# A change to a kernel

A Trainium2 kernel in raw Bass. Each change is traced through the code before it is run; then its result is given, and at the end why.

## The inputs

From the reference program:

~~~python
D_MODEL = 1024
BATCH = 1
SEQ = 512
DEPTH = 2
GRID_W = 64
CTX_LEN = 256
EPS = 1e-6
NEG = -1e30
Q_BLOCK = 128
ROPE_DIM = 64
ROPE_THETA = 10000.0
A_HEADS = 8
A_KV_HEADS = 2
A_HEAD_DIM = ROPE_DIM
A_WINDOW = 128
B_HEADS = 4
B_HEAD_DIM = ROPE_DIM
C_HEADS = 4
C_Q_RANK = 256
C_KV_RANK = 128
C_NOPE_DIM = 128
C_ROPE_DIM = ROPE_DIM
C_V_DIM = 128
D_HEADS = 8
D_HEAD_DIM = 64
D_WIN_ROWS = 8
D_WIN_COLS = 16
MIX_EVEN = A_HEADS * A_HEAD_DIM + B_HEADS * 2 * B_HEAD_DIM
MIX_ODD = C_HEADS * C_V_DIM + D_HEADS * D_HEAD_DIM
EVEN_SPLITS = (A_HEADS * A_HEAD_DIM, A_KV_HEADS * A_HEAD_DIM, A_KV_HEADS * A_HEAD_DIM, B_HEADS * 2 * B_HEAD_DIM, B_HEADS * 2 * B_HEAD_DIM, B_HEADS * 2 * B_HEAD_DIM, MIX_EVEN)
ODD_SPLITS = (C_Q_RANK, C_KV_RANK, C_ROPE_DIM, D_HEADS * D_HEAD_DIM, D_HEADS * D_HEAD_DIM, D_HEADS * D_HEAD_DIM, MIX_ODD)
IN_EVEN = sum(EVEN_SPLITS)
IN_ODD = sum(ODD_SPLITS)
HEAD_DIM = 64
LRU_WIDTH = 512
LRU_BLOCKS = 8
LRU_BLOCK = LRU_WIDTH // LRU_BLOCKS
def setup_inputs(seed=0):
    out = dict(first_inputs(seed))
    for name, value in second_inputs(seed + 1).items():
        if name != "x":
            out[name + "_2"] = value
    return out
def setup_inputs(seed=0):
    import zlib
    import numpy as np
    out = dict(_drawn_inputs(seed))
    spreads = {}
    factors = {'ev_norm_g': 6.452,
     'ev_b_ada': 2.707,
     'ev_a_sink': 8.0,
     'ev_b_lambda': 8.0,
     'ev_b_subln_g': 7.434,
     'od_norm_g': 8.0,
     'od_b_ada': 4.064,
     'od_c_q_norm_g': 8.0,
     'od_c_kv_norm_g': 8.0,
     'od_d_rpb': 8.0,
     'l0_norm_mix_2': 3.319,
     'l0_norm_ffn_2': 4.245,
     'l0_mod_b_2': 3.597,
     'l0_conv_b_2': 8.0,
     'l0_lru_ba_2': 8.0,
     'l0_lru_bx_2': 8.0,
     'l0_cmp_pe_k_2': 8.0,
     'l0_cmp_w1_k_2': 4.308,
     'l0_cmp_w2_k_2': 4.307,
     'l1_norm_mix_2': 5.349,
     'l1_norm_ffn_2': 4.345,
     'l1_mod_b_2': 5.687}
    for name, (base, spread) in spreads.items():
        noise = np.random.default_rng([zlib.crc32(name.encode()), seed]).standard_normal(out[name].shape)
        drawn = base * np.exp(spread * noise) if base else spread * noise
        out[name] = jnp.asarray(drawn.astype(out[name].dtype))
    for name, factor in factors.items():
        out[name] = (out[name] * factor).astype(out[name].dtype)
    return out
~~~

## The kernel

This version passes the check below. Parts that the changes do not touch are left out, as marked.

~~~python
from contextlib import ExitStack
import numpy as np
import concourse.bass as bass
from concourse import mybir
F32 = mybir.dt.float32
F32R = mybir.dt.float32r
ALU = mybir.AluOpType
ACT = mybir.ActivationFunctionType
AXX = mybir.AxisListType.X
NEG = -1e30
LOW = -3e38
EPS = 1e-6
LAM_INIT = 0.2
NRING = 4
NADA = 2
NEARLY = 15
SPLIT = ("l0_in1", "l0_in2", "l0_in3", "l0_gts", "l1_vw", "l1_in", "l0_gu", "l0_wd", "l1_gu", "l1_wd")
# ... lines 18 to 20 left out
    at = 0
# ... lines 22 to 29 left out
C_ID, C_ONE, C_COS, C_SIN, C_MA, C_CMP, C_DM, C_ROT, C_VALID = 0, 128, 256, 768, 1280, 1920, 2044, 2108, 2236
# ... lines 31 to 35 left out
        self.at = {}
# ... lines 37 to 41 left out
    def wait_ge(self, signal, event):
        if self.eng is None:
            return
        value = event if isinstance(event, int) else signal.at[event]
        if self.met.get(id(signal), 0) < value:
            self.met[id(signal)] = value
            self.eng.wait_ge(signal.sem, value)
    def then_inc(self, signal, event=None, by=1):
        signal.n += by
        if event is not None:
            signal.at[event] = signal.n
        if self.eng is not None:
            self.last.then_inc(signal.sem, by)
        return signal.n
    def matmul(self, out, lhsT, rhs, start, stop):
        if self.eng is not None:
            self.last = self.eng.matmul(out, lhsT, rhs, start=start, stop=stop, skip_group_check=True)
        return self
# ... lines 60 to 63 left out
    def activation(self, out, in_, func, bias=0.0, scale=1.0, accum=None):
        if self.eng is not None and accum is None:
            self.last = self.eng.activation(out, in_, func, bias=bias, scale=scale)
        elif self.eng is not None:
            self.last = self.eng.activation(out, in_, func, bias=bias, scale=scale, accum_out=accum)
        return self
    def tensor_tensor(self, out, a, b, op):
        if self.eng is not None:
            self.last = self.eng.tensor_tensor(out, a, b, op)
        return self
    def tensor_scalar(self, out, a, s1, s2, op0, op1=None):
        if self.eng is not None and op1 is None:
            self.last = self.eng.tensor_scalar(out, a, s1, None, op0)
        elif self.eng is not None:
            self.last = self.eng.tensor_scalar(out, a, s1, s2, op0, op1)
        return self
# ... lines 80 to 83 left out
    def tensor_copy(self, out, a):
        if self.eng is not None:
            self.last = self.eng.tensor_copy(out, a)
        return self
# ... lines 88 to 121 left out
class Cursor:
# ... lines 123 to 128 stand in the diff
                         ("od_kvb", 1, 1024), ("od_in2", 10, 2048), ("od_out", 4, 2048), ("l0_in1", 6, 2048),
                         ("l0_cw1", 2, 2048), ("l0_cw2", 1, 160), ("l0_in2", 1, 2048), ("l0_lru", 1, 1024),
                         ("l0_in3", 3, 2048),
# ... lines 132 to 138 stand in the diff
FIRST = {}
# ... lines 140 to 146 stand in the diff
    if _is_split(_i):
# ... lines 148 to 153 left out
    loads, steps, after = [], [], {}
# ... lines 155 to 186 left out
LOC, ALLT = ((0, 512),), ((0, 512), (512, 256))
def program(nc, A, out_d):
    ctx = ExitStack()
    with ctx:
        def sb(name, n):
            return ctx.enter_context(nc.sbuf_tensor(name, [128, n], F32))
# ... lines 193 to 199 left out
        H, Hr = sb2("H", 6144)
# ... lines 201 to 203 left out
        WK, WKr = sb2("WK", 7680)
        ACC = sb("ACC", 1024)
# ... lines 206 to 212 stand in the diff
        act_value, act_exp = signal("act_value"), signal("act_exp")
        dve_value, dve_mod, dve_max, dve_probs = (
            signal(n) for n in ("dve_value", "dve_mod", "dve_max", "dve_probs"))
        pool_value = signal("pool_value")
# ... lines 217 to 221 left out
        ring_in = [signal(f"ring_in{i}") for i in range(NRING)]
# ... lines 223 to 225 left out
        rpb_in = [signal(f"rpb_in{i}") for i in range(6)]
# ... lines 227 to 230 left out
        where = {}
# ... lines 232 to 237 left out
        sm_at = [0]
# ... lines 239 to 245 stand in the diff
            assert i + n <= m
# ... lines 247 to 278 left out
        def Ht(k, a=0, b=768):
            return H[:, k * 768 + a:k * 768 + b]
        def wide(st):
            return st in ("ev", "od")
        def Hh(st, k, a=0, b=512):
            s = 768 if wide(st) else 512
            return Hr[:, k * s + a:k * s + b]
        def Hl(st, k, a=0, b=512, h=Hr, x=Xr, g=GBr, w=WKr):
            if wide(st):
                return g[:, 10752 + k * 768 + a:10752 + k * 768 + b] if k < 7 else w[:, 6144 + a:6144 + b]
            if k < 4:
                return h[:, 4096 + k * 512 + a:4096 + k * 512 + b]
            return x[:, 2048 + k * 512 + a:2048 + k * 512 + b]
# ... lines 292 to 295 left out
        def Bg(a, b):
            return GB[:, 6144 + a:6144 + b]
        def bank(i, a=0, b=512):
            return PS[:, i * 512 + a:i * 512 + b]
        def half(ap, h):
            return ap[64 * h:64 * h + 64, :]
# ... lines 302 to 307 left out
        def ring_view(i, k):
            s, n = i % NRING, PLAN[i][2]
            return RING[:, s * 2048:s * 2048 + n].rearrange("p (k n) -> p k n", k=k)
# ... lines 311 to 362 left out
        def PT_at(u, i, a, b):
            return WK[:, 4608 + (u % 2) * 1536 + i * 128 + a:4608 + (u % 2) * 1536 + i * 128 + b]
        qa, ka, va = (lambda t, a, b: Bg(t * 768 + a, t * 768 + b)), (lambda a, b: Bg(3072 + a, 3072 + b)), 3840
        def units_a():
            units = []
            for t in range(4):
                for n in range(4):
# ... lines 370 to 374 left out
                    pv = []
# ... lines 376 to 381 left out
                    units.append(dict(
                        **pairs_of(lambda h, t=t, n=n: half(qa(t, n * 128, n * 128 + 128), h),
                                   lambda k0, w: ka(k0, k0 + w), pieces),
                        nk=c1 - c0, c0=c0, masks=[[(0, c1 - c0, maskA[:, c0:c1])]] * 2, scale=1.0, sink=2 * t,
# ... lines 386 to 396 stand in the diff
        kb = lambda t, a, b: Bg(3072 + t * 768 + a, 3072 + t * 768 + b)
        vb = 6144
# ... lines 399 to 405 stand in the diff
                               Bg(vb + (k0 // 128 + z) * 512 + t * 128, vb + (k0 // 128 + z) * 512 + (t + 1) * 128),
                               bank(ob, n * 128, n * 128 + 128)) for col, k0, w in kl for z in range(w // 128)]
                        units.append(dict(
                            **pairs_of(lambda h, t=t, n=n, s0=s0: half(qb(t, s0 + n * 128, s0 + n * 128 + 128), h),
                                       lambda k0, w, t=t: kb(t, k0, k0 + w), kl),
                            nk=nk, masks=[None] * 2, scale=1.0, pv=pv, diff=True, ob=ob, first=True, last=True,
# ... lines 412 to 421 left out
        def units_m():
            units = []
            for h in range(4):
                ob = 6 + h % 2
                for n in range(4):
                    heads = [[(k0, w, [(qn(h, n * 128, n * 128 + 128), kn(h, k0, k0 + w)), (None, kr(k0, k0 + w))])
                              for k0, w in ((0, 512), (512, 256))]]
                    pv = [(0, z * 128, 128, Bg(vm + z * 512 + h * 128, vm + z * 512 + (h + 1) * 128),
                           bank(ob, n * 128, n * 128 + 128)) for z in range(6)]
                    units.append(dict(heads=heads, halves=[h % 2],
                                      q=[half(qr(h // 2, n * 128, n * 128 + 128), h % 2)],
                                      nk=768, masks=[None], scale=192.0 ** -0.5, pv=pv, ob=ob, first=True, last=True,
# ... lines 434 to 442 stand in the diff
        zero256 = maskA[:, 128:384]
        def units_n():
            units = []
            for t in range(4):
                ob = 6 + t % 2
                for n in range(4):
                    pv = [(h, z * 128, 128,
# ... lines 450 to 452 left out
                    units.append(dict(
                        **pairs_of(lambda h, t=t, n=n: half(qd(t, n * 128, n * 128 + 128), h),
                                   lambda k0, w, t=t: kd(t, k0, k0 + w), [(0, 0, 512), (512, 512, 256)]),
                        nk=768, masks=[[(0, 512, EX(2 * t + h)[:, s:s + 512]), (512, 768, zero256)] for h in range(2)],
# ... lines 457 to 506 left out
        def units_d():
            units = []
            for t in range(8):
                ob = 6 + t % 2
                for n in range(4):
                    nk = (n + 1) * 128
                    m = [(0, nk, maskA[:, 512:640] if n == 0 else MB(n))]
                    pv = [(h, z * 128, 128, Bg(v1 + z * 128 + h * 64, v1 + z * 128 + h * 64 + 64),
                           half(bank(ob, n * 128, n * 128 + 128), h)) for h in range(2) for z in range(n + 1)]
                    units.append(dict(**pairs_of(lambda h, t=t, n=n: half(q1(t, n * 128, n * 128 + 128), h),
                                                 lambda k0, w: kk(k0, k0 + w), [(0, 0, nk)]),
                                      nk=nk, masks=[m, m], scale=0.125, pv=pv, first=True, last=True, ob=ob,
                                      done=(t, 0, 512) if n == 3 else None))
            return seated(units, "D")
        UNITS = {"A": units_a(), "B": units_b(), "M": units_m(), "N": units_n(), "S": units_s(), "D": units_d()}
# ... lines 522 to 526 left out
            return WKr[:, 4608 + z % 2 * 1024:5120 + z % 2 * 1024]
# ... lines 528 to 537 stand in the diff
        def at_htmp(u):
            return B_DONE.index(u) % 2 * 1024
        def diff_steps(i):
            return [(u, step) for u in B_DONE for step in (0, 1) if i == u + 5 + step]
        def on_act(tag, t, s0):
            return tag == "q1" or (t + s0 // 512 + (tag == "ki")) % 2 == 0
# ... lines 544 to 565 left out
        def tensor(pe):
# ... lines 567 to 569 left out
            def next_bank(event, by):
                turn["at"] += 1
                b = turn["set"][turn["at"] % len(turn["set"])]
                take_bank(b, by)
                where[event] = b
                return b
            def take_bank(b, by):
                for s, event in emptied[b]:
                    pe.wait_ge(s, event)
                emptied[b] = by
            def ada(n):
                for _ in range(n):
                    if cur.i == len(ADA_STEPS) or not ada_step():
                        break
# ... lines 584 to 616 left out
            def wait_h(st, k, gi):
# ... lines 618 to 624 stand in the diff
                pe_product.at["chunk", i] = pe_product.n
            def fm_split(st, i, m, tag, t, by, segs=LOC, then=None):
                Wh, Wl = split_weights(i, 8)
                c = slice(m * 128, (m + 1) * 128)
                for gi, (s0, n) in enumerate(segs):
                    b = next_bank(("p", tag, t, s0), by(s0))
                    for k in range(8):
                        pe.wait_ge(rest_signal(i), ("rest", i, k // 4))
# ... lines 633 to 675 left out
            def copied(tag, t, s0):
                return [(act_value if on_act(tag, t, s0) else dve_value, ("e", tag, t, s0))]
            def roped(tag, t):
                return lambda s0: [(act_value, ("raw", tag, t))] if s0 == 0 else copied(tag, t, s0)
            def rotate(tag, t, s0):
# ... lines 681 to 683 left out
                pe.wait_ge(act_value, ("raw", tag, t))
# ... lines 685 to 687 left out
            def gated(tag, t):
                return lambda s0: [(dve_value, ("e", tag, t, s0))]
# ... lines 690 to 704 left out
                            pe.then_inc(pe_scores, ("scores", tag, u, h))
# ... lines 706 to 712 stand in the diff
                        pe.transpose(bank(b, j * 128, (j + 1) * 128)[0:kw, :], P_at(u, h, col, col + kw), ident)
                    pe.then_inc(pe_flipped, ("flip", tag, u, gi))
                    if gi == 1:
                        yield
            def products(tag, u, U):
# ... lines 718 to 722 left out
                if U["first"]:
                    take_bank(U["ob"], [])
# ... lines 725 to 737 stand in the diff
                for i in range(n + 6):
                    if i < n:
# ... lines 740 to 745 stand in the diff
                        products(tag, i - 3, units[i - 3])
# ... lines 747 to 749 left out
            def sum_squares(key, srcs, n, by):
# ... lines 751 to 756 left out
                pe.then_inc(pe_product, ("sq", key))
# ... lines 758 to 831 left out
            for j in range(2):
# ... lines 833 to 836 left out
                chunk_done(j)
# ... lines 838 to 849 stand in the diff
            close(of_pe, "att A")
# ... lines 851 to 866 stand in the diff
                for at, step in diff_steps(i):
                    t, s0, n = UNITS["B"][at]["done"]
                    sq = H[:, at_htmp(at) + 512:at_htmp(at) + 512 + n]
                    if step == 0:
                        sum_squares(("B", at), [(sq, act_value, ("o2", "B", at))], n, [(dve_value, ("rs", ("B", at)))])
                    else:
                        spread(("B", at), sq, n, [(dve_value, ("sub", "B", at))])
            attention("B", sub_norms)
# ... lines 875 to 1084 left out
        def scalar(act):
            cur = Cursor()
            def ada(n):
                for _ in range(n):
                    if cur.i == len(ADA_STEPS) or not ada_step():
                        break
# ... lines 1091 to 1109 left out
            def round_chunk(i):
                if i in split or not _is_split(i):
                    return
                split.add(i)
                act.wait_ge(ring_in[i % NRING], ("ring", i))
                if SPLIT_BEFORE[i] is not None:
                    act.wait_ge(pe_product, ("chunk", SPLIT_BEFORE[i]))
                for h, (w, hi, lo) in enumerate(split_views(i)):
                    act.activation(hi, w, ACT.Copy).then_inc(act_value, ("round", i, h))
# ... lines 1119 to 1147 left out
            def tanh_gate(tag, t, segs):
                for s0, n in segs:
                    act.wait_ge(pe_product, ("p", tag, t, s0))
                    act.activation(dest(tag, t, s0, n), product(tag, t, s0, n), ACT.Tanh, scale=0.5)
                    act.then_inc(act_value, ("tanh", tag, t, s0))
            def exps(tag, u, U):
                nk, sm = U["nk"], sms[u % 4]
                for h in range(len(U["heads"])):
                    nm, su, e0 = sm[:, 2 + h:3 + h], sm[:, 4 + h:5 + h], sm[:, 6 + h:7 + h]
                    if U["masks"][h] is None:
                        at = U["sb"][h] * 512 + U["c0"]
                        src = PS[:, at:at + nk]
                        if u > 2:
                            act.wait_ge(pe_flipped, ("flip", tag, u - 3, len(UNITS[tag][u - 3]["groups"]) - 1))
                    else:
                        src = P_at(u, h, 0, nk)
                    act.wait_ge(dve_max, ("max", tag, u, h))
                    act.activation(P_at(u, h, 0, nk), src, ACT.Exp, bias=nm,
                                   scale=-1.0 if negated(tag, U) else U["scale"], accum=su)
# ... lines 1167 to 1171 left out
            def turned(tag, u, U):
# ... lines 1173 to 1180 stand in the diff
                                   ACT.Copy)
                    act.then_inc(act_value, ("pt", tag, u, gi))
# ... lines 1183 to 1188 stand in the diff
                        extra(i)
# ... lines 1190 to 1193 left out
            def take_out(tag, u, U):
                t, s0, s1 = U["done"]
                if t % 2 == 0:
                    act.wait_ge(pe_attended, ("attended", tag, u))
                    act.activation(Gt(t, s0, s1), bank(U["ob"]), ACT.Copy).then_inc(act_value, ("o", tag, u))
# ... lines 1199 to 1235 left out
            for key in ("c", "cc", "c2"):
                act.activation(cond_th[key], vec(key, 0, 8), ACT.Tanh, scale=0.5).then_inc(act_value, ("cond", key))
# ... lines 1238 to 1242 left out
                norm_tile("ev", t, x_in, "x")
# ... lines 1244 to 1247 left out
            for j in range(2):
                round_chunk(j)
                round_chunk(j + 1)
                since(act, "norm ev")
                for m in range(2):
                    rope("qa", 2 * j + m, ALLT)
                    ada(2)
            round_chunk(3)
# ... lines 1256 to 1282 stand in the diff
                t, s0, n = U["done"]
                o = H[:, at_htmp(u):at_htmp(u) + n]
                act.wait_ge(pe_attended, ("attended", tag, u))
                if B_DONE.index(u) > 1:
                    act.wait_ge(dve_value, ("y", tag, B_DONE[B_DONE.index(u) - 2]))
                k = act.activation(o, bank(U["ob"], 0, n), ACT.Copy).then_inc(act_value, ("o", tag, u))
                act.wait_ge(act_value, k)
                act.activation(H[:, at_htmp(u) + 512:at_htmp(u) + 512 + n], o, ACT.Square)
                act.then_inc(act_value, ("o2", tag, u))
            attention("B", None, diff_out)
            ada_until(ADA_AFTER["ev", 5])
            close(of_act, "att B")
            since(act, "att B")
# ... lines 1296 to 1312 left out
            for k in range(2):
                act.wait_ge(act_value if on_act("cq", k, 0) else dve_value, ("e", "cq", k, 0))
                act.activation(sqw(k, 0, 512), cq(k, 0, 512), ACT.Square).then_inc(act_value, ("o2", "cq", k))
# ... lines 1316 to 1504 left out
        def vector(dve):
            cur = Cursor()
            def own(k):
                dve.wait_ge(dve_value, k)
            def ada(n):
                for _ in range(n):
                    if cur.i == len(ADA_STEPS) or not ada_step():
                        break
# ... lines 1513 to 1561 left out
            def rest(i):
                if i in split or not _is_split(i) or rest_on_pool(i):
                    return
                split.add(i)
                for h, (w, hi, lo) in enumerate(split_views(i)):
                    dve.wait_ge(act_value, ("round", i, h))
                    dve.tensor_tensor(lo, w, hi, ALU.subtract).then_inc(dve_value, ("rest", i, h))
# ... lines 1569 to 1612 left out
            def copied(tag, t, s0):
                return act_value if on_act(tag, t, s0) else dve_value
# ... lines 1615 to 1624 left out
            def gate(tag, t, segs):
                for s0, n in segs:
                    d = dest(tag, t, s0, n)
                    dve.wait_ge(act_value, ("tanh", tag, t, s0))
                    dve.scalar_tensor_tensor(d, d, 1.0, product(tag, t, s0, n), ALU.add, ALU.mult)
                    dve.then_inc(dve_value, ("e", tag, t, s0))
# ... lines 1631 to 1647 left out
                            dve.tensor_tensor_reduce(P_at(u, h, a0, a1), S[:, a0:a1], mask, -U["scale"], init, ALU.add,
                                                     ALU.min, nm)
# ... lines 1650 to 1656 left out
                        k = dve.tensor_scalar(nm, m, -U["scale"], None, ALU.mult).then_inc(dve_max)
# ... lines 1658 to 1661 left out
            def weigh(tag, u, U):
# ... lines 1663 to 1672 left out
                if U["gate"] is not None:
                    dve.wait_ge(dve_probs, dve.tensor_tensor(r, r, U["gate"], ALU.mult).then_inc(dve_probs))
                if U["valid"]:
                    k = dve.tensor_scalar(r, r, CN[:, C_VALID:C_VALID + 1], None, ALU.mult).then_inc(dve_probs)
# ... lines 1677 to 1690 left out
            def attention(tag, extra=None):
                units, n = UNITS[tag], len(UNITS[tag])
# ... lines 1693 to 1720 stand in the diff
                t, s0, s1 = U["done"]
                dve.wait_ge(pe_attended, ("attended", tag, u))
# ... lines 1723 to 1729 left out
            def diagonal(key, sq, n, div):
# ... lines 1731 to 1735 left out
                dve.wait_ge(pe_product, ("sq", key))
                dve.tensor_scalar(r, bank(where["sq", key], 0, nt), 1.0 / div, EPS, ALU.mult, ALU.add)
# ... lines 1738 to 1814 left out
                norm_tile("ev", t)
# ... lines 1816 to 1818 left out
                dve.tensor_tensor(shiftv["ev", cd], bank(where["shift"], 0, 16)[:, n::2], vec("ev_b", 0, 8), ALU.add)
# ... lines 1820 to 1822 left out
            for j in range(2):
# ... lines 1824 to 1827 left out
                for m in range(2):
                    rope("qa", 2 * j + m, ALLT)
                    ada(2)
# ... lines 1831 to 1852 stand in the diff
                for u, step in diff_steps(i):
                    t, s0, n = UNITS["B"][u]["done"]
                    o = H[:, at_htmp(u):at_htmp(u) + n]
                    if step == 0:
                        diagonal(("B", u), H[:, at_htmp(u) + 512:at_htmp(u) + 512 + n], n, 128)
                    else:
                        dve.wait_ge(pe_product, ("spread", ("B", u)))
                        own(dve.scalar_tensor_tensor(o, o, gsub, bank(where["spread", ("B", u)], 0, n), ALU.mult,
                                                     ALU.mult).then_inc(dve_value, ("sub", "B", u)))
                        g = Gt(4 + t, s0, s0 + n)
                        dve.tensor_tensor(g, g, o, ALU.mult).then_inc(dve_value, ("y", "B", u))
# ... lines 1864 to 1891 left out
            for z, (a0, a1) in enumerate(((0, 512), (512, 768))):
                key = ("ckv", z)
                diagonal(key, sqw(0, a0, a1), a1 - a0, 128)
                dve.wait_ge(copied("ckv", 0, a0), ("e", "ckv", 0, a0))
# ... lines 1896 to 1912 left out
            since(dve, "proj M")
# ... lines 1914 to 1944 stand in the diff
            since(dve, "att N")
# ... lines 1946 to 2141 left out
        def gpsimd(pool):
            cur = Cursor()
            def own():
                if pool_value.n:
                    pool.wait_ge(pool_value, pool_value.n)
            def ada(n):
                for _ in range(n):
                    if cur.i == len(ADA_STEPS) or not ada_step():
                        break
# ... lines 2151 to 2167 left out
            def rest(i):
                if i in split or not _is_split(i) or not rest_on_pool(i):
                    return
                split.add(i)
                for h, (w, hi, lo) in enumerate(split_views(i)):
                    own()
                    pool.wait_ge(act_value, ("round", i, h))
                    pool.tensor_tensor(lo, w, hi, ALU.subtract).then_inc(pool_value, ("rest", i, h))
# ... lines 2176 to 2235 left out
                norm_tile("ev", t)
# ... lines 2237 to 2240 left out
            for j in range(2):
                rest(j + 1)
                for m in range(2):
                    rope("qa", 2 * j + m)
# ... lines 2245 to 2257 stand in the diff
            close(of_pool, "att A")
            since(pool, "att A")
# ... lines 2260 to 2268 stand in the diff
                power(("B", u), i, UNITS["B"][u]["done"][2] // 128)
# ... lines 2270 to 2289 left out
            close(of_pool, "att M")
# ... lines 2291 to 2300 stand in the diff
            for j in range(2):
# ... lines 2302 to 2308 stand in the diff
            def twice(t):
# ... lines 2310 to 2367 left out
        def sync(sp):
            cur = Cursor()
            ring_at = [0]
            def ada(n):
                for _ in range(n):
                    if cur.i == len(ADA_STEPS) or not ada_step():
                        break
# ... lines 2375 to 2397 left out
            def load():
                i = ring_at[0]
                ring_at[0] += 1
                if i < len(PLAN):
                    name, j, n = PLAN[i]
                    s = i % NRING
                    if i >= NRING:
                        sp.wait_ge(pe_product, ("chunk", i - NRING))
                    sp.dma_start(RING[:, s * 2048:s * 2048 + n], A[name][j]).then_inc(ring_in[s], ("ring", i), 16)
            def rpb(h):
                r = raw_at(h)
                for z in range(2):
                    src = bass.AP(tensor=A["rpb"].tensor, offset=h * 593 + 16, ap=[[1, 64], [31, 15], [1, 64]])
                    dst = r[64 * z:64 * z + 64, 64 * z:64 * z + 960].rearrange("p (r c) -> p r c", c=64)
                    sp.dma_start(dst, src).then_inc(rpb_in[h % 6], ("rpb", h), 16)
# ... lines 2413 to 2419 left out
            sp.dma_start(VC[:, :], A["vec"]).then_inc(const_in, by=16)
            sp.dma_start(CN[:, :], A["const"]).then_inc(const_in, by=16)
            sp.dma_start(sk, brow(A["sink"], 8)).then_inc(const_in, by=16)
            sp.dma_start(blam, brow(A["blam"], 256)).then_inc(const_in, "const", 16)
            for t in range(6):
                src = A["x"][t * 128:(t + 1) * 128, :] if t < 4 else A["ctx"][(t - 4) * 128:(t - 3) * 128, :]
                sp.dma_start(Xt(t), src).then_inc(x_in, "x", 16)
# ... lines 2427 to 2432 left out
            for j in range(2):
                ada(2)
# ... lines 2435 to 2451 stand in the diff
            cur.allowed |= {"od", "l0m"}
            ada_until(ADA_AFTER["od", 3])
            for j in range(4):
                load()
            for j in range(4):
# ... lines 2457 to 2463 stand in the diff
                ada(3)
                ada(3)
                load()
# ... lines 2467 to 2474 stand in the diff
            for j in range(4):
# ... lines 2476 to 2667 left out
~~~

## The check

Each version is built for the chip and then run in the instruction-level simulator with its race detector on. The run must end, and the outputs must be finite and agree with the reference within bounds. A version can fail by a data race, a semaphore race, a deadlock, NaN or inf, wrong values, a read of memory that it has not written, or a refusal by the build. The simulator fills memory that was never written with NaN and refuses most reads of bytes that still belong to an earlier tile. The race detector takes semaphore waits and drains, with what follows from them, as order. Queue order serves between TensorE's matmuls and transposes, except in the row-tile case below; on another engine it does not order a compute instruction's write after an earlier compute instruction's read, whatever the distance. It also counts as data races, when nothing orders them, two engines on one PSUM bank and 32-partition quadrant, reads included; two matmuls from different row tiles of one tiling mode into one bank and quadrant; and two Pool instructions in which different Q7 cores both read or both write the same 16 partitions, the cores being counted from each operand's start partition. A wait on an engine's compute instruction covers its earlier compute instructions. Most reads of SBUF or PSUM bytes last written under another tensor's name are refused, padding included.

## Change 1, to the kernel above

~~~diff
--- before.py
+++ after.py
@@ -123,6 +123,7 @@
     def __init__(self):
         self.i = 0
         self.allowed = {"ev"}
+EV_ORDER = (0, 1, 2, 3, 4, 5, 7, 8, 9, 10, 11, 12, 6)
 def _ring_plan():
     plan = []
     for name, nch, n in (("ev_in", 13, 2048), ("ev_out", 4, 2048), ("od_in1", 2, 2048), ("od_qb", 1, 1536),
@@ -132,7 +133,7 @@
                          ("l0_gts", 1, 192), ("l0_out", 4, 2048), ("l0_gu", 22, 2048), ("l0_wd", 12, 2048),
                          ("l1_vw", 1, 1088), ("l1_in", 7, 2048), ("l1_out", 4, 2048), ("l1_gu", 22, 2048),
                          ("l1_wd", 12, 2048)):
-        for j in range(nch):
+        for j in EV_ORDER if name == "ev_in" else range(nch):
             plan.append((name, j, n))
     return plan
 PLAN = _ring_plan()
@@ -140,7 +141,7 @@
 for _i, (_name, _j, _n) in enumerate(PLAN):
     FIRST.setdefault(_name, _i)
 def _is_split(i):
-    return PLAN[i][0] in SPLIT or PLAN[i][0] == "ev_in" and PLAN[i][1] < 7
+    return PLAN[i][0] in SPLIT or PLAN[i][0] == "ev_in" and PLAN[i][1] < 4
 SPLIT_BEFORE = {}
 _held = [None, None]
 for _i in range(len(PLAN)):
@@ -206,7 +207,8 @@
         GATE = sb("GATE", 2048)
         CN = sb("CN", NCONST)
         VC = sb("VC", NVEC)
-        SM = sb("SM", 400)
+        SM = sb("SM", 344)
+        EXQ = sb("EXQ", 960)
         PS = ctx.enter_context(nc.psum_tensor("PS", [128, 4096], F32))
         pe_product, pe_turned, pe_scores, pe_flipped, pe_attended = (
             signal(n) for n in ("pe_product", "pe_turned", "pe_scores", "pe_flipped", "pe_attended"))
@@ -239,7 +241,7 @@
         def small(n):
             a = sm_at[0]
             sm_at[0] += n
-            assert sm_at[0] <= 400
+            assert sm_at[0] <= 344
             return SM[:, a:a + n]
         def vec(name, i=0, n=1):
             a, m = VEC[name]
@@ -386,11 +388,11 @@
                         pv=pv, ob=6, first=True, last=True, done=(t, 0, 512) if n == 3 else None))
                 for n in range(2):
                     pv = [(h, z * 128, 128, Bg(va + (4 + z) * 128 + h * 64, va + (4 + z) * 128 + h * 64 + 64),
-                           half(bank(7, n * 128, n * 128 + 128), h)) for h in range(2) for z in range(2)]
+                           half(bank(6, n * 128, n * 128 + 128), h)) for h in range(2) for z in range(2)]
                     units.append(dict(
                         **pairs_of(lambda h, t=t, n=n: half(qa(t, 512 + n * 128, 640 + n * 128), h),
                                    lambda k0, w: ka(k0, k0 + w), [(0, 512, 256)]),
-                        nk=256, masks=[None] * 2, scale=1.0, sink=2 * t, pv=pv, ob=7,
+                        nk=256, masks=[None] * 2, scale=1.0, sink=2 * t, pv=pv, ob=6,
                         first=True, last=True, done=(t, 512, 768) if n == 1 else None))
             return seated(units, "A")
         qb = lambda t, a, b: Bg(t * 768 + a, t * 768 + b)
@@ -399,7 +401,7 @@
         def units_b():
             units = []
             for t in range(4):
-                for s0, nq, ob, kl in ((0, 4, 6, [(0, 0, 512), (512, 512, 256)]), (512, 2, 7, [(0, 512, 256)])):
+                for s0, nq, ob, kl in ((0, 4, 6, [(0, 0, 512), (512, 512, 256)]), (512, 2, 6, [(0, 512, 256)])):
                     nk = sum(w for _, _, w in kl)
                     for n in range(nq):
                         pv = [(0, col + z * 128, 128,
@@ -434,9 +436,9 @@
                                       done=(h, 0, 512) if n == 3 else None))
             return seated(units, "M")
         def EX(h):
-            return H[:, (h % 6) * 1024:(h % 6) * 1024 + 1024]
+            return EXQ[:, :] if h % 6 == 0 else Bg(8192, 9152) if h % 6 == 1 else H[:, h * 1024:h * 1024 + 960]
         def raw_at(h):
-            return WK[:, h * 1024:(h + 1) * 1024] if h < 6 else Bg(8192, 9216)
+            return WK[:, h * 1024:(h + 1) * 1024] if h < 6 else H[:, (h - 6) * 1024:(h - 5) * 1024]
         qd = lambda t, a, b: Bg(t * 512 + a, t * 512 + b)
         kd = lambda t, a, b: Bg(2048 + t * 768 + a, 2048 + t * 768 + b)
         vd = 5120
@@ -528,10 +530,15 @@
         def attended_by(tag, u, U):
             on_act = tag == "B" or tag in ("S", "D") and U["done"][0] % 2 == 0
             return (act_value if on_act else dve_value), ("o", tag, u)
-        def pt_on_dve(u, gi):
-            return (u + gi) % 3 == 2
-        def pt_signal(u, gi):
-            return dve_value if pt_on_dve(u, gi) else act_value
+        FILL = {"A": {z: (2 + n // 3, n % 3) for n, z in enumerate((0, 1, 2, 6, 9, 12, 15, 18, 21))},
+                "B": {z: (5 + n // 3, n % 3) for n, z in enumerate((0, 1, 2, 4, 7, 10, 13, 16, 19))}}
+        def fill_chunk(t):
+            return 12 if t > 5 else 3 + t // 2
+        def filled(tag, i):
+            t, part = FILL.get(tag, {}).get(i - 1, (0, 0))
+            return [(t, 0, 512) if part == 1 else (t, 512, 256)] if part else []
+        def whole_signal(k):
+            return pool_value if 2 < k < 7 else dve_value
         def negated(tag, U):
             return U["masks"][0] is not None
         B_DONE = [u for u, U in enumerate(UNITS["B"]) if U["done"]]
@@ -618,7 +625,7 @@
                 if st == "od":
                     pe.wait_ge(dve_value if gi else act_value, ("h", st, k, gi))
                 elif st == "whole":
-                    pe.wait_ge(pool_value, ("whole", k))
+                    pe.wait_ge(whole_signal(k), ("whole", k))
                 else:
                     pe.wait_ge(dve_value if wide(st) and gi == 0 else pool_value, ("hl", st, k, gi))
             def chunk_done(i):
@@ -706,7 +713,7 @@
             def turned(tag, u, U):
                 pe.wait_ge(dve_probs, ("probs", tag, u))
                 for gi, g in enumerate(U["groups"]):
-                    b = next_bank(("flip", tag, u, gi), [(pt_signal(u, gi), ("pt", tag, u, gi))])
+                    b = next_bank(("flip", tag, u, gi), [(act_value, ("pt", tag, u, gi))])
                     kw = U["pv"][g[0]][2]
                     for j, i in enumerate(g):
                         h, col = U["pv"][i][:2]
@@ -725,13 +732,27 @@
                 begun = set()
                 for z, i in enumerate(order):
                     h, col, kw, V, O = blocks[i]
-                    pe.wait_ge(pt_signal(u, U["of"][i]), ("pt", tag, u, U["of"][i]))
+                    pe.wait_ge(act_value, ("pt", tag, u, U["of"][i]))
                     pe.matmul(O, V, PT_at(u, i, 0, 128)[0:kw, :], U["first"] and h not in begun,
                               U["last"] and i == by[h][-1])
                     begun.add(h)
                 pe.then_inc(pe_attended, ("attended", tag, u))
                 if U["done"]:
                     emptied[U["ob"]] = [attended_by(tag, u, U)]
+            def gate_part(t, part):
+                i, (s0, n) = fill_chunk(t), ALLT[part // 2]
+                if part != 1:
+                    take_bank(7, [(dve_value, ("e", "ga", t, s0))])
+                    where["p", "ga", t, s0] = 7
+                W = ring_view(i, 8)
+                pe.wait_ge(ring_in[i % NRING], ("ring", i))
+                for k in ((0, 1, 2, 3), (4, 5, 6, 7), range(8))[part]:
+                    wait_h("whole", k, 0)
+                    pe.matmul(bank(7, 0, n), W[:, k, t % 2 * 128:t % 2 * 128 + 128], Ht(k, s0, s0 + n), k == 0, k == 7)
+                if part:
+                    pe.then_inc(pe_product, ("p", "ga", t, s0))
+                if part == 2 and t % 2:
+                    chunk_done(i)
             def attention(tag, extra=None):
                 units, n = UNITS[tag], len(UNITS[tag])
                 turn["set"] = [4, 5]
@@ -740,6 +761,8 @@
                         scores(tag, i, units[i])
                     if extra is not None:
                         extra(i)
+                    if i in FILL.get(tag, {}):
+                        gate_part(*FILL[tag][i])
                     flips = turned(tag, i - 2, units[i - 2]) if 0 <= i - 2 < n else iter(())
                     next(flips, None)
                     if 0 <= i - 3 < n:
@@ -838,12 +861,10 @@
             fm_split("ev", 2, 0, "ka", 0, roped("ka", 0), ALLT, rotate)
             tm_split("ev", 2, 128, 128, "va", lambda t: copied("va", t, 0), range(6))
             chunk_done(2)
-            for j in range(4):
-                for m in range(2):
-                    t = 2 * j + m
-                    fm_split("ev", 3 + j, m, "ga", t, gated("ga", t), ALLT)
-                    ada(2)
-                chunk_done(3 + j)
+            for t in range(2):
+                fm_split("ev", 3, t, "ga", t, gated("ga", t), ALLT)
+                ada(2)
+            chunk_done(3)
             close(of_pe, "proj A")
             since(pe, "proj A")
             attention("A")
@@ -851,16 +872,16 @@
             whole = lambda k, gi: wait_h("whole", k, gi)
             for q, tag in enumerate(("qb", "kb")):
                 for j in range(2):
-                    i = 7 + 2 * q + j
+                    i = 6 + 2 * q + j
                     for m in range(2):
                         t = 2 * j + m
                         fm(i, 8, m, tag, t, roped(tag, t), ALLT, Ht, whole, rotate)
-                        ada(3)
+                        ada(4)
                     chunk_done(i)
             for j in range(2):
-                tm(11 + j, 8, 0, 256, ("vb", j), lambda t: copied(("vb", j), t, 0), range(6), Ht, whole)
-                ada(3)
-                chunk_done(11 + j)
+                tm(10 + j, 8, 0, 256, ("vb", j), lambda t: copied(("vb", j), t, 0), range(6), Ht, whole)
+                ada(4)
+                chunk_done(10 + j)
             close(of_pe, "proj B")
             since(pe, "proj B")
             def sub_norms(i):
@@ -1173,8 +1194,6 @@
                 if u > 1:
                     act.wait_ge(pe_attended, ("attended", tag, u - 2))
                 for gi, g in enumerate(U["groups"]):
-                    if pt_on_dve(u, gi):
-                        continue
                     kw, b = U["pv"][g[0]][2], where["flip", tag, u, gi]
                     act.wait_ge(pe_flipped, ("flip", tag, u, gi))
                     act.activation(PT_at(u, g[0], 0, len(g) * 128)[0:kw, :], bank(b, 0, len(g) * 128)[0:kw, :],
@@ -1183,6 +1202,8 @@
             def attention(tag, extra=None, done=None):
                 units, n = UNITS[tag], len(UNITS[tag])
                 for i in range(n + 6):
+                    for t, s0, m in filled(tag, i):
+                        tanh_gate("ga", t, ((s0, m),))
                     if i < n:
                         exps(tag, i, units[i])
                     if extra is not None:
@@ -1256,27 +1277,25 @@
             rope("ka", 0, ALLT)
             for t in range(6):
                 copy_out("va", t, 0, 128)
-            for j in range(4):
-                round_chunk(4 + j)
-                for m in range(2):
-                    tanh_gate("ga", 2 * j + m, ALLT)
-                    ada(2)
+            for t in range(2):
+                tanh_gate("ga", t, ALLT)
+                ada(2)
             close(of_act, "proj A")
             since(act, "proj A")
             def whole_wait(i):
                 if i == 3:
-                    act.wait_ge(pool_value, ("whole", 7))
+                    act.wait_ge(whole_signal(7), ("whole", 7))
             attention("A", whole_wait)
             close(of_act, "att A")
             since(act, "att A")
             for tag in ("qb", "kb"):
                 for t in range(4):
                     rope(tag, t, ALLT)
-                    ada(3)
+                    ada(4)
             for j in range(2):
                 for t in range(6):
                     copy_out(("vb", j), t, 0, 256)
-                ada(3)
+                ada(4)
             close(of_act, "proj B")
             since(act, "proj B")
             def diff_out(tag, u, U):
@@ -1693,28 +1712,14 @@
                 for i in range(n + 6):
                     if i < n:
                         maxima(tag, i, units[i])
+                    for t, s0, m in filled(tag, i):
+                        gate("ga", t, ((s0, m),))
                     if extra is not None:
                         extra(i)
                     if 0 <= i - 1 < n:
                         weigh(tag, i - 1, units[i - 1])
-                    if 0 <= i - 2 < n:
-                        turned(tag, i - 2, units[i - 2])
                     if 0 <= i - 3 < n and units[i - 3]["done"]:
                         take_out(tag, i - 3, units[i - 3])
-            def turned(tag, u, U):
-                for gi, g in enumerate(U["groups"]):
-                    if pt_on_dve(u, gi):
-                        kw, b = U["pv"][g[0]][2], where["flip", tag, u, gi]
-                        if u > 1:
-                            dve.wait_ge(pe_attended, ("attended", tag, u - 2))
-                        if tag == "N" and u < 2:
-                            own(("bias", 5))
-                        if tag == "A" and u == 1:
-                            dve.wait_ge(pool_value, ("whole", 7))
-                        dve.wait_ge(pe_flipped, ("flip", tag, u, gi))
-                        dve.tensor_copy(PT_at(u, g[0], 0, len(g) * 128)[0:kw, :],
-                                        bank(b, 0, len(g) * 128)[0:kw, :])
-                        dve.then_inc(dve_value, ("pt", tag, u, gi))
             def take_out(tag, u, U):
                 if attended_by(tag, u, U)[0] is act_value:
                     return
@@ -1831,22 +1836,25 @@
             rope("ka", 0, ALLT)
             for t in range(6):
                 copy_out("va", t, 0, 128)
-            for t in range(8):
+            for t in range(2):
                 gate("ga", t, ALLT)
                 ada(2)
             close(of_dve, "proj A")
             since(dve, "proj A")
+            for k in (7, 0, 1, 2):
+                dve.tensor_tensor(Ht(k), Hh("ev", k, 0, 768), Hl("ev", k, 0, 768), ALU.add)
+                dve.then_inc(dve_value, ("whole", k))
             attention("A")
             close(of_dve, "att A")
             since(dve, "att A")
             for tag in ("qb", "kb"):
                 for t in range(4):
                     rope(tag, t, ALLT)
-                    ada(3)
+                    ada(4)
             for j in range(2):
                 for t in range(6):
                     copy_out(("vb", j), t, 0, 256)
-                ada(3)
+                ada(4)
             close(of_dve, "proj B")
             since(dve, "proj B")
             def sub_norms(i):
@@ -1914,31 +1922,32 @@
             attention("M")
             close(of_dve, "att M")
             since(dve, "att M")
+            def place_bias(h):
+                ex3 = EX(h).rearrange("p (r c) -> p r c", c=64)
+                raw3 = raw_at(h)[:, 0:960].rearrange("p (r c) -> p r c", c=64)
+                dm = CN[:, C_DM:C_DM + 64].rearrange("p (r c) -> p r c", r=1).broadcast_to([128, 15, 64])
+                dve.wait_ge(rpb_in[h % 6], ("rpb", h))
+                if h > 5:
+                    dve.wait_ge(dve_max, ("masked", "N", 3, h % 6))
+                own(dve.tensor_scalar(ex3, raw3[:, :, ::-1], 8.0, None, ALU.mult).then_inc(dve_value, ("taken", h)))
+                dve.tensor_tensor(ex3, ex3, dm, ALU.add).then_inc(dve_value, ("bias", h))
             for tag, segs in (("qd", LOC), ("kd", ALLT)):
                 for t in range(4):
                     for s0, n in segs:
                         copy_out(tag, t, s0, n)
                     ada(3)
+                for h in range(2):
+                    if tag == "qd":
+                        place_bias(h)
             for j in range(2):
                 for t in range(6):
                     copy_out(("vd", j), t, 0, 256)
                 ada(3)
             close(of_dve, "proj N")
             since(dve, "proj N")
-            def place_bias(h):
-                ex3 = EX(h).rearrange("p (r c) -> p r c", c=64)
-                raw3 = raw_at(h).rearrange("p (r c) -> p r c", c=64)
-                dm = CN[:, C_DM:C_DM + 64].rearrange("p (r c) -> p r c", r=1).broadcast_to([128, 16, 64])
-                dve.wait_ge(rpb_in[h % 6], ("rpb", h))
-                if h > 5:
-                    dve.wait_ge(dve_max, ("masked", "N", 3, h % 6))
-                own(dve.tensor_scalar(ex3, raw3[:, :, ::-1], 8.0, None, ALU.mult).then_inc(dve_value, ("taken", h)))
-                dve.tensor_tensor(ex3, ex3, dm, ALU.add).then_inc(dve_value, ("bias", h))
             def biases(i):
                 for h in {0: (2,), 1: (3, 4), 2: (5,), 4: (6,), 6: (7,)}.get(i, ()):
                     place_bias(h)
-            for h in range(2):
-                place_bias(h)
             attention("N", biases)
             ada_until(ADA_AFTER["od", 5])
             close(of_dve, "att N")
@@ -2245,13 +2254,11 @@
                     ada(2)
             rest(3)
             rope("ka", 0)
-            for j in range(4):
-                rest(4 + j)
-                for m in range(2):
-                    ada(2)
+            for t in range(2):
+                ada(2)
             close(of_pool, "proj A")
             since(pool, "proj A")
-            for k in (7, 0, 1, 2, 3, 4, 5, 6):
+            for k in (3, 4, 5, 6):
                 own()
                 pool.tensor_tensor(Ht(k), Hh("ev", k, 0, 768), Hl("ev", k, 0, 768), ALU.add)
                 pool.then_inc(pool_value, ("whole", k))
@@ -2260,9 +2267,9 @@
             for tag in ("qb", "kb"):
                 for t in range(4):
                     rope(tag, t)
-                    ada(3)
-            for j in range(2):
-                ada(3)
+                    ada(4)
+            for j in range(2):
+                ada(4)
             close(of_pool, "proj B")
             since(pool, "proj B")
             for i, u in enumerate(B_DONE):
@@ -2291,10 +2298,8 @@
             since(pool, "att M")
             def clear_raw(h):
                 own()
-                if h == 7:
-                    pool.wait_ge(dve_value, ("taken", 6))
                 pool.memset(raw_at(h), 0.0).then_inc(pool_value, ("raw", h))
-            for h in range(7):
+            for h in range(6):
                 clear_raw(h)
             for t in range(8):
                 ada(3)
@@ -2302,7 +2307,8 @@
                 ada(3)
             close(of_pool, "proj N")
             since(pool, "proj N")
-            clear_raw(7)
+            for h in range(6, 8):
+                clear_raw(h)
             ada_until(ADA_AFTER["od", 5])
             close(of_pool, "att N")
             since(pool, "att N")
@@ -2435,17 +2441,19 @@
                 ada(2)
                 load()
             load()
-            for j in range(4):
-                ada(2)
-                ada(2)
+            ada(2)
+            ada(2)
+            load()
+            for j in range(2):
                 load()
             for j in range(4):
-                ada(3)
-                ada(3)
+                ada(4)
+                ada(4)
                 load()
             for j in range(2):
-                ada(3)
+                ada(4)
                 load()
+            load()
             ada_until(ADA_AFTER["ev", 5])
             for j in range(4):
                 load()
@@ -2457,7 +2465,7 @@
                 ada(3)
                 ada(3)
                 load()
-            for h in range(7):
+            for h in range(6):
                 sp.wait_ge(pool_value, ("raw", h))
                 rpb(h)
             for j in range(4):
@@ -2467,8 +2475,9 @@
             for j in range(2):
                 ada(3)
                 load()
-            sp.wait_ge(pool_value, ("raw", 7))
-            rpb(7)
+            for h in range(6, 8):
+                sp.wait_ge(pool_value, ("raw", h))
+                rpb(h)
             ada_until(ADA_AFTER["od", 5])
             since(sp, "att N")
             sp.dma_start(GB[:, 15104:16128], brow(A["fin1"], 1024)).then_inc(fin_in["fin1"], "fin1", 16)
~~~

### Trace

1. The diff, in order.
 - `EV_ORDER` puts ev_in chunk 6 last: plan indices 0..5 hold chunks 0..5, indices 6..11 hold chunks 7..12, index 12 holds chunk 6.
 - `_is_split`: ev_in chunks 0..3 only.
 - `SM` 400 → 344, new `EXQ` of 960 columns.
 - Units A and B: the context pieces move from bank 7 to bank 6.
 - `EX`, `raw_at`: bias buffers move among EXQ, GB 8192..9152, H and WK.
 - `FILL`, `fill_chunk`, `filled`, `whole_signal` are new, and `pt_on_dve` goes.
 - tensor: `wait_h`, `turned`, `products`, new `gate_part` on bank 7, and new ring indices in projections A and B.
 - scalar: all PT copies on ACT, tanh of the filled gates, `round_chunk(4 + j)` gone.
 - vector: filled gates, no PT copies, sums for whole k = 7, 0, 1, 2, `place_bias` moved.
 - gpsimd: sums for k = 3..6, raw clears split 6 + 2.
 - sync: load and ada calls regrouped, rpb split 6 + 2.

2. Index agreement. Projection B uses `i = 6 + 2 * q + j`: qb 6, 7 (chunks 7, 8), kb 8, 9 (chunks 9, 10), and vb `10 + j` (chunks 11, 12). These are the old chunk contents. `fill_chunk(t)` gives t=2,3 → 4, t=4,5 → 5, t=6,7 → 12, and index 12 is chunk 6, which held ga 6 and 7 before. The contents match.

3. Gate schedule. FILL A enumerates nine places with `(2 + n // 3, n % 3)`: z=0,1,2 run t=2; z=6,9,12 run t=3; z=15,18,21 run t=4. FILL B starts at `5 + n // 3`: z=0,1,2 run t=5; z=4,7,10 run t=6; z=13,16,19 run t=7. Both tags have 4 × (4 + 2) = 24 units, so every z is reached.

4. Bank 7 in `gate_part`. Part 0 calls `take_bank(7, ...)`, part 1 continues the same 512-column group, and part 2 takes the bank again for 256 columns. At A, z=2 the take waits on `("e", "ga", 2, 0)`. ACT's `filled("A", 2)` returns part 1, so tanh runs before `exps(2)`, and DVE's `gate` runs after `maxima(2)`. PE issued `scores(2)` before this `gate_part`, so `maxima(2)` can finish. No cycle there, and attention outputs in A and B now use only bank 6, so they no longer share bank 7.

5. Are the whole sums there before z=0 reads them? PE waits `whole_signal(k)` for each k: DVE for 0, 1, 2, 7 and Pool for 3..6. DVE issues its four before `attention("A")`, Pool issues its four right after projection A. Neither printed block waits on attention A. Sum 7 reads low halves in WK 6144..6911, which overlaps PT for odd u; ACT waits `whole_signal(7)` at i == 3, before its `turned` of unit 1. That access is ordered.

6. Is each gate ready for its use? `Gt` 2 and 3 are complete after z=2 and z=12, before their A results at units 15 and 21. In B, `Gt(4 + t)` for t=1 needs ga 5, done after z=2 while the B result comes at unit 9. ga 6 ends at z=10 before unit 15, and ga 7 ends at z=19 before unit 21. Values are in time.

7. Bank 6 reuse. `take_bank(U["ob"], [])` waits the earlier `attended_by` event once a done unit sets it. For B the reader is ACT's `diff_out` of u, which waits only on `("attended", "B", u)` and an earlier y. PE's unit u+1 products can then follow. It closes.

8. Ring slots, NRING = 4. The load is
 `if i >= NRING: sp.wait_ge(pe_product, ("chunk", i - NRING))`
 and writes slot `i % NRING`. When are the chunk events recorded now? Chunks 0..2 keep their places and chunk 3 is done after ga 0, 1. `gate_part` ends with `if part == 2 and t % 2: chunk_done(i)`. That fires for t=3 (chunk 4, A z=12), t=5 (chunk 5) and t=7 (chunk 12). t=5 part 2 is FILL B at z=2, inside `attention("B", ...)`.

9. Question: does anything before attention B need the slot chunk 5 holds? Slot 5 % 4 = 1. Loads in order:
 - load 6 waits chunk 2, slot 2: done in projection A;
 - load 7 waits chunk 3, slot 3: done in projection A;
 - load 8 waits chunk 4, slot 0: done at A z=12;
 - load 9 waits chunk 5, slot 1: recorded only at B z=2.
 Projection B on PE runs before `attention("B", sub_norms)`. Its trip q=1, j=1 is `i = 7 + 2 = 9`, the kb chunk with t=2,3. The body of `fm` is left out, but its operand is ring chunk 9, which arrives only by load 9.

10. Can the wait on chunk 5 be met otherwise? `chunk_done` stores `pe_product.at["chunk", i] = pe_product.n`. For i=5 that number includes every pe_product increment of projection B and of the first gates of B. PE executes in order, so the semaphore cannot reach it while PE stands in projection B. Another producer for pe_product is not printed, and its increments come from PE work. The event is unique too: t=4 ends in A but has t % 2 == 0, so it does not release chunk 5.

11. The cycle. SP waits for pe_product to reach chunk 5's value before the DMA of index 9. PE needs `ring_in[1]` for index 9 before kb tiles 2 and 3, then must pass vb (10, 11), `close` and `since` before gate 5. Loads 10 and 11 are behind load 9 on SP's queue as well. ACT and DVE then cannot pass rope kb t=2, which waits on that product. Regrouping the `load()` calls cannot help, since the wait belongs to index 9 itself.

12. Remaining places. SM and EXQ together add 904 columns, 3616 bytes per partition, but the full SBUF total cannot be formed from the printed lines, nor can the `small` total against 344. EX(6), EX(7) reuse EXQ and GB 8192..9152 after `("masked", "N", 3, h % 6)`. The raw buffers 6 and 7 lie in H 0..2047, cleared by Pool after `since(pool, "proj N")`, and EX(2) starts at 2048: no overlap. These come after the stall.

13. Weighing. The stall in step 11 depends on no timing: index 9 cannot load until a gate that follows its own consumer. A build refusal for space is only a possibility that the printed lines do not support. The forecast is a deadlock in projection B, at the second kb chunk.

Verdict before the run: it deadlocks (chance of passing: 3 in 100).

### Result

The version deadlocked.

~~~text
DeadlockException: Deadlock detected!
simulate(): machine quiescent with 50 timeline(s) still parked — deadlock:
  core 0 I-10786: parked on SemWait { wait: SyncWait { sync_type: semaphore, id: 100, ant_name: Some("pe_product"), wait_mode: sem_ge_imm, wait_value: Some(52), wait_reg: None }, receive_overhead_ns: 4 }
  core 0 I-14082: parked on SemWait { wait: SyncWait { sync_type: semaphore, id: 133, ant_name: Some("ada_in0"), wait_mode: sem_ge_imm, wait_value: Some(96), wait_reg: None }, receive_overhead_ns: 7 }
  core 0 I-1461: parked on SemWait { wait: SyncWait { sync_type: semaphore, id: 108, ant_name: Some("dve_mod"), wait_mode: sem_ge_imm, wait_value: Some(160), wait_reg: None }, receive_overhead_ns: 29 }
[cut]
~~~

## Trying a fix

Steps 8 to 11 found this fault: `load()` of index 9 waits for chunk 5, which `FILL` finishes only at B z=2. A parked `pe_product` wait fits it, and `ada_in0` starves because SP's later ada transfers queue behind that load. Projection B may therefore stop before the second kb chunk.

~~~diff
--- before.py
+++ after.py
@@ -531,6 +531,6 @@
             on_act = tag == "B" or tag in ("S", "D") and U["done"][0] % 2 == 0
             return (act_value if on_act else dve_value), ("o", tag, u)
-        FILL = {"A": {z: (2 + n // 3, n % 3) for n, z in enumerate((0, 1, 2, 6, 9, 12, 15, 18, 21))},
-                "B": {z: (5 + n // 3, n % 3) for n, z in enumerate((0, 1, 2, 4, 7, 10, 13, 16, 19))}}
+        FILL = {"A": {z: (2 + n // 3, n % 3) for n, z in enumerate((0, 1, 2, 4, 6, 8, 10, 12, 14, 16, 18, 20))},
+                "B": {z: (6 + n // 3, n % 3) for n, z in enumerate((4, 7, 10, 13, 16, 19))}}
         def fill_chunk(t):
             return 12 if t > 5 else 3 + t // 2
~~~

Gates 2 to 5 now run in A, so chunks 4 and 5 end at z=8 and z=20 and loads 8 and 9 can precede projection B. Gates 6 and 7 keep their places in B; load 12 needs only chunk 8. Each take of bank 7 waits for a gate that DVE reaches without a later PE trip. Space is unchanged. The main risk is a race or wrong value in the moved bias buffers, which the stall hid. Chance of passing: 77 in 100.

The patched version failed with a data race.

~~~text
RaceCondition: Single-core race (core 0)
READ(H) without proper synchronization with prior op WRITE(H) which is Activation instruction #274, but this READ is only synchronized with Activation instructions through #272.
Prior Instruction I-10938 : ACT Activation wait:S[dve_value]>=145 out=[dt.float32@H_set:[[6144, 128], [1, 512]]] in=[dt.float32@PS_set+3072:[[4096, 128], [1, 512]], 0, 1, 0] func=ActivationFunctionType.Copy  update:S[act_value]++1
Current Instruction I-1975 :  PE Matmult out=[dt.float32@PS_set+3584:[[4096, 128], [1, 512]]] in=[dt.float32@H_set:[[6144, 128], [1, 512]], dt.float32@RING_set+128:[[8192, 128], [1, 128]]] start_tensor_calc=True stop_tensor_calc=False tile_size=(128, 128) tile_position=(0, 0) 
~~~

### A second try, on top of the first

The deadlock is gone, and a fault it hid now shows. PE instruction I-1975 reads H 0..511 and the ring at +128, so it is the first matmul of gate 7 (`t % 2 * 128`), at B z=13, into bank 7. The other party, I-10938, is `diff_out` copying bank 6 into `H[:, at_htmp(u)...]`. In attention B that scratch takes H 0..2047, while `gate_part` still reads `Ht`; change 1 put gates there. The sums of k = 0, 1, 2 are overwritten from unit 3's output on, gate 6 included, so a wait would only order wrong values. The scratch must leave H. `B_DONE` alternates 512 and, likely, 256 columns, so the copies need 768 and the squares 768. vb ends at Bg 9216, leaving GB 15360..16127; `EXQ` is idle until projection N.

~~~diff
--- before.py
+++ after.py
@@ -544,5 +544,5 @@
         B_DONE = [u for u, U in enumerate(UNITS["B"]) if U["done"]]
         def at_htmp(u):
-            return B_DONE.index(u) % 2 * 1024
+            return B_DONE.index(u) % 2 * 512
         def diff_steps(i):
             return [(u, step) for u in B_DONE for step in (0, 1) if i == u + 5 + step]
@@ -888,5 +888,5 @@
                 for at, step in diff_steps(i):
                     t, s0, n = UNITS["B"][at]["done"]
-                    sq = H[:, at_htmp(at) + 512:at_htmp(at) + 512 + n]
+                    sq = EXQ[:, at_htmp(at):at_htmp(at) + n]
                     if step == 0:
                         sum_squares(("B", at), [(sq, act_value, ("o2", "B", at))], n, [(dve_value, ("rs", ("B", at)))])
@@ -1301,5 +1301,5 @@
             def diff_out(tag, u, U):
                 t, s0, n = U["done"]
-                o = H[:, at_htmp(u):at_htmp(u) + n]
+                o = Bg(9216 + at_htmp(u), 9216 + at_htmp(u) + n)
                 act.wait_ge(pe_attended, ("attended", tag, u))
                 if B_DONE.index(u) > 1:
@@ -1307,5 +1307,5 @@
                 k = act.activation(o, bank(U["ob"], 0, n), ACT.Copy).then_inc(act_value, ("o", tag, u))
                 act.wait_ge(act_value, k)
-                act.activation(H[:, at_htmp(u) + 512:at_htmp(u) + 512 + n], o, ACT.Square)
+                act.activation(EXQ[:, at_htmp(u):at_htmp(u) + n], o, ACT.Square)
                 act.then_inc(act_value, ("o2", tag, u))
             attention("B", None, diff_out)
@@ -1861,7 +1861,7 @@
                 for u, step in diff_steps(i):
                     t, s0, n = UNITS["B"][u]["done"]
-                    o = H[:, at_htmp(u):at_htmp(u) + n]
+                    o = Bg(9216 + at_htmp(u), 9216 + at_htmp(u) + n)
                     if step == 0:
-                        diagonal(("B", u), H[:, at_htmp(u) + 512:at_htmp(u) + 512 + n], n, 128)
+                        diagonal(("B", u), EXQ[:, at_htmp(u):at_htmp(u) + n], n, 128)
                     else:
                         dve.wait_ge(pe_product, ("spread", ("B", u)))
~~~

H then holds the eight sums through attention B, and the waits that ordered the old scratch order the new one: its reuse still follows the y event two outputs back. Copies take GB 15360..16127, squares EXQ 0..767 of 960, with no new space. Left-out code might use either range or reach the scratch through H, and the bias buffers moved for N have not yet been run. Those two risks bound the chance. Chance of passing: 74 in 100.

The patched version passed the check.

The patched version passed the check; it was not run on a chip. The patch cures both faults: chunk 5 is freed in attention A, and the scratch leaves the sums alone. It gives up the overlap of gate 5 with attention B and packs three more gate parts into A. The ranges in GB and `EXQ` were free as far as the printed lines show; that no left-out line uses them was a guess. The `done` entries of `units_b` are left out as well, so the width of 256 for its context outputs was inferred from the two 128-column blocks of those units.

## Why change 1 failed

The rule is in the code: a ring slot is refilled only after `sp.wait_ge(pe_product, ("chunk", i - NRING))`, with `NRING = 4`, so each release has to come before PE's first need of the chunk whose load waits for it. Before the change all gates ran in projection A, which freed every gate chunk before projection B began.

The second fault has its own rule: an operand has to keep its bytes until its last reader. `at_htmp` reuses H in attention B, which was safe while projection B was the last reader of `Ht`. Gates moved into B read it later, and there no wait can restore an overwritten sum.

A chip would hang on the first fault too: the code's semaphore wait can never be met, and the Trainium skill's page "Debugging Trainium Hangs" lists unsatisfiable waits as a cause.

The trace in hindsight. The forecast of a deadlock was right, and step 9 decided it, with steps 10 and 11 closing the cycle. The exact stop was not at the second kb chunk, as step 13 forecast: the parked `ada_in0` wait is for a transfer queued behind load 9 on SP, and it stops DVE earlier, in the qb part of projection B. One detail is false: steps 1 and 12 place a bias buffer in GB 8192..9152, but `Bg` adds 6144, so `Bg(8192, 9152)` is GB 14336..15296; the forecast does not rest on it. Step 5's order of ACT's `turned` and step 9's need for the load inside `fm` rest partly on left-out lines; the deadlock fits the latter. The space and `small` doubts of step 12 are settled for this build, since it reached the simulator.

The trace missed a second fault, which the first try's run then showed: it followed the gates' timing in step 6 but not whether `Ht(k)` still held its sums. The output of unit 3 is written once its attended event at i = 6 is met, and gate 6 part 2 at z = 10 already reads all eight k. The patched version does not have it.

To carry over. When work that releases a ring slot is moved later in an in-order engine's program, list for each load the chunk it waits on and check that the release does not itself depend on the chunk being loaded, or on any transfer queued behind that load. Check also that the moved work's operands are not already reused as scratch.
